# A change to a kernel

A Trainium2 kernel in raw Bass. Each change is traced through the code before it is run; then its result is given, and at the end why.

## The inputs

From the reference program:

~~~python
D_MODEL = 1024
BATCH = 1
SEQ = 256
DEPTH = 1
CTX_LEN = 256
GRID_W = 64
EPS = 1e-6
HG_HEADS = 4
HG_DK = 128
HG_DV = 128
HG_KDIM = HG_HEADS * HG_DK
HG_WIDTH = HG_HEADS * HG_DV
CHUNK = 32
HY_WIDTH = 512
HY_SHORT = 3
HY_EMB = 33
HY_FILTER_HIDDEN = 64
HY_FILTER_SCALE = 0.05
HY_DECAY_TARGET = 1e-2
HY_FAST_PCT = 0.3
HY_SLOW_PCT = 1.5
SPLIT_POINTS = (HG_KDIM, 2 * HG_KDIM, 3 * HG_KDIM, 3 * HG_KDIM + HG_WIDTH,
                3 * HG_KDIM + 2 * HG_WIDTH, 3 * HG_KDIM + 2 * HG_WIDTH + 3 * HY_WIDTH)
IN_WIDTH = 3 * HG_KDIM + 2 * HG_WIDTH + 3 * HY_WIDTH + 2 * D_MODEL
N_GROUPS = 4
EXPERTS_PER_GROUP = 8
TOP_K = 2
D_EXPERT = 512
F32 = jnp.float32
DEPTH_2 = 2
N_RET_HEADS = 4
RET_HEAD_DIM = 128
N_GLA_HEADS = 4
GLA_KEY_DIM = 64
GLA_VAL_DIM = 128
GLA_GATE_RANK = 16
GLA_GATE_NORM = 16.0
D_FF = 4 * D_MODEL
CHUNK_2 = 64
ROPE_BASE = 10000.0
LN2 = 0.6931471805599453
RET_W = N_RET_HEADS * RET_HEAD_DIM
GLA_K = N_GLA_HEADS * GLA_KEY_DIM
MIX_W = RET_W + GLA_V
def setup_inputs(seed=0):
    out = dict(first_inputs(seed))
    for name, value in second_inputs(seed + 1).items():
        if name != "x":
            out[name + "_2"] = value
    return out
def setup_inputs(seed=0):
    import zlib
    import numpy as np
    out = dict(_drawn_inputs(seed))
    spreads = {}
    factors = {'ctx': 8.0,
     'c_ctx': 8.0,
     'ada_b': 3.046,
     'norm1_g': 3.208,
     'hgrn_lb': 4.907,
     'hgrn_norm_g': 6.71,
     'hy_conv_b': 8.0,
     'hy_filt_b1': 3.816,
     'hy_filt_freq1': 5.273,
     'hy_filt_freq2': 6.138,
     'moe_router_g_b': 28.287,
     'moe_router_e_b': 24.729,
     'norm1_g_2': 4.085,
     'gla_gate_b_2': 3.722,
     'gla_norm_g_2': 8.0,
     'norm2_g_2': 4.344,
     'final_g_2': 2.712,
     'norm2_g': 2.979}
    for name, (base, spread) in spreads.items():
        noise = np.random.default_rng([zlib.crc32(name.encode()), seed]).standard_normal(out[name].shape)
        drawn = base * np.exp(spread * noise) if base else spread * noise
        out[name] = jnp.asarray(drawn.astype(out[name].dtype))
    for name, factor in factors.items():
        out[name] = (out[name] * factor).astype(out[name].dtype)
    return out
~~~

## The kernel

This version passes the check below. Parts that the changes do not touch are left out, as marked.

~~~python
from contextlib import ExitStack
import numpy as np
import concourse.bass as bass
from concourse import mybir
F32 = mybir.dt.float32
F32R = mybir.dt.float32r
BF16 = mybir.dt.bfloat16
I32 = mybir.dt.int32
ALU = mybir.AluOpType
ACT = mybir.ActivationFunctionType
AX = mybir.AxisListType
P = 128
D = 1024
KT = D // P
L = 256
# ... lines 16 to 18 left out
HG_H, HG_D, HG_C = 4, 128, 32
# ... lines 20 to 23 left out
FT = FE // P
# ... lines 25 to 117 left out
def build(nc, T, out):
    ctx = ExitStack()
    with ctx:
# ... lines 121 to 123 left out
        def S(name):
            if name not in sems:
                sems[name] = ctx.enter_context(nc.semaphore(name))
            return sems[name]
# ... lines 128 to 134 left out
        RS = sb("RS", [P, 2 * L])
        lbc = sb("lbc", [P, 40])
        npass = sb("npass", [1, 8], I32)
        mrow = [sb("mod_rows", [P, 512])[:, :], RS[:, :]]
        et = sb("chunk_decay", [P, 64])
        AR = 25600
        with ExitStack() as once:
# ... lines 142 to 145 left out
            H = shared("H", [P, KT, 2 * L])
# ... lines 147 to 151 left out
        ps = [ctx.enter_context(nc.psum_tensor(f"bank{b}", [P, 512], F32))[:, :] for b in range(8)]
# ... lines 153 to 158 left out
        def vec(name, a=0, n=1):
            lo = VOFF[name][0] + a
            return vecs[:, lo:lo + n]
        def A(off, n):
            assert off + n <= AR, (off, n)
            return ar[:, off:off + n]
        def AR3(off, a, b):
            return ar_r[:, off:off + a * b].rearrange("p (a b) -> p a b", a=a)
        def A3(off, a, b):
            return A(off, a * b).rearrange("p (a b) -> p a b", a=a)
        ADA1, WIN, MERGE, MOE = 0, 4, 36, 40
# ... lines 170 to 174 left out
        END = MLP1 + 16
        WIN_ORDER = [1, 0, 3, 2, 4, 5, 6, 7, 8, 9, 10, 11]
# ... lines 177 to 183 stand in the diff
            return w[bass.ds(a, n), :].rearrange("(k p) n -> p k n", p=P)
        def slot(n):
# ... lines 186 to 190 left out
        def as_cols(n, w=512, slot=slot):
            return slot(n)[:, 0:KT * w].rearrange("p (k n) -> p k n", k=KT)
# ... lines 193 to 195 left out
        def eslot(c):
            s = c % MRING
            return ring[s][:, :] if s < RING else H[:, :, :].rearrange("p k n -> p (k n)") if s == 4 else A(E5, 4096)
        def by_blocks(row, half):
# ... lines 200 to 206 stand in the diff
        def _(sp):
            def load(n, src, dst, loop=None):
# ... lines 209 to 211 left out
            for n in range(RING):
                load(n, cols(T["ada_w"], n * 512, 512), as_cols(n))
# ... lines 214 to 220 stand in the diff
            load(MERGE, rows(T["w_proj_a"], 0, 512), as_rows(MERGE))
            load(MERGE + 1, rows(T["w_proj_b"], 0, 512), as_rows(MERGE + 1))
            for j in range(2):
                n = MERGE + 2 + j
                load(n, cols(T["w_out"], j * 512, 512), as_cols(n))
            def expert(c, name, e, turns=None):
# ... lines 227 to 230 left out
                elif c == 5 and turns is None:
                    sp.wait_ge(S("phase"), 4 * (PHASES.index("merged") + 1))
# ... lines 233 to 264 left out
            for l, first, mlp in ((0, L0, MLP0), (1, L1, MLP1)):
# ... lines 266 to 270 left out
                with sp.Fori(0, 4) as i:
                    n = mlp
                    per = 8 if l == 0 else 4
                    for h in range(2):
                        load(n, cols(T["w_mlp1_2"][l], (i * 2 + h) * 512, 512), as_cols(n), i * per)
                        n += 1
                        if l == 0:
                            for a in range(2):
                                load(n, cols(T["ada_w_2"][1], (i * 4 + h * 2 + a) * ADA_COLS, ADA_COLS), as_cols(n, ADA_COLS), i * per)
# ... lines 280 to 286 left out
            sp.wait_ge(S("phase"), 4 * len(PHASES))
            sp.wait_ge(out_sem, 16 * 4)
        Qt = A3(0, HG_H, L)
        Vn = A3(1024, 4, 512)
        Gt = A3(3072, HG_H, L)
        K2 = [A3(4096 + 4096 * d, HG_H, 2 * L) for d in range(2)]
        L2 = [A3(6144 + 4096 * d, HG_H, 2 * L) for d in range(2)]
# ... lines 294 to 301 stand in the diff
        f_tab, f_dec = A(15360 + 2048, 1024), A3(15360 + 3072, 2, 512)
        f_z, f_w1, f_w2, f_w3 = A(19456, L), A(19712, 64), A(19776, 64), A(19840, 1024)
        f_h1, f_h2, f_t = A(20864, L), A(21120, L), A(21376, L)
        f_fw = A3(15360, 2, 512)
        f_inv0 = A(16384, 1024)
# ... lines 307 to 313 stand in the diff
        OSQ = A3(1024, HG_H, L)
        ORS = A3(2048, HG_H, L)
        GL = A3(4096, 16, L)
        CV = A3(8192, 12, L)
# ... lines 318 to 401 left out
        def phase_end(eng, name, wait=True):
            eng.drain().then_inc(S("phase"), 1)
            if wait:
                eng.wait_ge(S("phase"), 4 * (PHASES.index(name) + 1))
# ... lines 406 to 412 left out
        def _(pe):
            pend = [0]
            tiles = [0]
            def mm(o, l, r, start=True, stop=True, inc=None):
                ins = nc.tensor.matmul(o, l, r, start=start, stop=stop, skip_group_check=True)
                if inc is not None:
                    ins.then_inc(S(inc), 1)
                elif pend[0]:
                    ins.then_inc(used, pend[0])
                    pend[0] = 0
                return ins
# ... lines 424 to 427 left out
            def tr(o, i, inc=None):
                ins = nc.tensor.transpose(o, i, ident)
                if inc is not None:
                    ins.then_inc(S(inc), 1)
            def flush():
                if pend[0]:
                    pe.drain().then_inc(used, pend[0])
                    pend[0] = 0
            def chunk_in(n, turns=0):
                pe.wait_ge(full[n % RING], arrived(n) + turns)
            def chunk_used(slots=1):
                flush()
                pend[0] = slots
            def tile_bank(nb=4):
                t = tiles[0]
                tiles[0] += 1
                if t >= 4:
                    pe.wait_ge(S("tile_free"), t - 3)
# ... lines 446 to 449 left out
            def ada(n, g, bank, v=0, V=1, ncols=512, turns=0, blk=1):
                o = ps[bank]
                chunk_in(n, turns)
                if v == 0:
                    pe.wait_ge(S("ada_out"), g + 1)
                for k in range(KT):
                    q, w = 32 * (k % 4), 14 + 16 * k - 2 * v
                    mm(o[q:q + 32, 0:ncols], silc[blk][:, w:w + 32], as_cols(n, ncols)[:, k, :], v == 0 and k < 4, v == V - 1 and k >= 4,
                       inc="ada_rows" if v == V - 1 and k == KT - 1 else None)
                chunk_used()
            def ada_turn(g, bank, row, V=1, ncols=512):
                pe.wait_ge(S("ada_rows_out"), g + 1)
                m = ncols // P
                for t in range(m):
                    mm(ps[bank][:, 2 * V * t:2 * V * (t + 1)], mrow[row][:, t * P:(t + 1) * P], fold[:, 0:2 * V],
                       inc="ada_turned" if t == m - 1 else None)
            def filters(d):
                for tb in range(2):
                    mm(ps[1 + tb], f_h2[0:64, tb * P:(tb + 1) * P], f_w3[0:64, d * 512:(d + 1) * 512], inc="filt_mm" if tb else None)
            def spectrum(d):
                pe.wait_ge(S("filt_dec"), d + 1)
                for ft in range(4):
# ... lines 472 to 474 left out
                    for tb in range(2):
                        tab = f_fw if d == 0 else f_tab.rearrange("p (a b) -> p a b", a=2)
                        mm(o, tab[:, tb, ft * P:(ft + 1) * P], f_nat[:, tb, :], d == 0 and tb == 0, d == 1 and tb == 1,
                           inc="filt_mm" if d and tb else None)
# ... lines 479 to 504 left out
            for j, c in enumerate(WIN_ORDER[:8]):
# ... lines 506 to 527 left out
                                "tile_done" if k == KT - 1 else None)
                    pe.wait_ge(S("filt_sin"), 2 + 2)
                for nt in range(2 if j == 0 else 0, 4):
                    o = tile_bank()
                    t = slice(nt * P, (nt + 1) * P)
                    for k in range(KT):
                        done = "tile_done" if k == KT - 1 else None
# ... lines 535 to 538 left out
                        else:
                            mm(o[:, 0:L], as_cols(n)[:, k, t], HX[:, k, :], k == 0, k == KT - 1, done)
                    turn_rows(nt)
                chunk_used()
                for i in BEHIND[j]:
                    n += 1
                    ada(n, 4 + i // 8, 6 + i // 8, i % 8, 8, blk=i // 8)
            flush()
            phase_end(pe, "projected")
            def gate_tile(j, nt):
                n = win(j)
                chunk_in(n)
                o = tile_bank()
# ... lines 552 to 561 stand in the diff
                        tr(ps[hh][:, j * P:(j + 1) * P], KC[d][:, h, tb * P:(tb + 1) * P], "turned" if j == 3 else None)
                pe.wait_ge(S("ke_ready"), d + 1)
                for hh in range(2):
                    for j in range(4):
# ... lines 566 to 583 stand in the diff
                    if bi:
                        pe.wait_ge(S("states_out"), 8 * d + 5)
                    for j in range(4):
                        r = slice(32 * j, 32 * j + 32)
                        for h in range(HG_H):
                            mm(ps[j][:, h * P:(h + 1) * P], KEN[r, tb * 4 + h, :], Vn[r, tb, h * P:(h + 1) * P],
                               inc="updates" if (j, h) == (3, 3) else None)
                    if bi == 0:
                        pe.wait_ge(S("masked"), 2 * d + 2)
# ... lines 593 to 614 stand in the diff
            def spectrum_half(f):
                if f:
                    pe.wait_ge(S("y_spec"), 1)
                for part in range(2):
# ... lines 619 to 629 stand in the diff
            pe.wait_ge(S("tables_in"), 32)
            pe.wait_ge(S("uv_ready"), 1)
            for tb in range(2):
                for c in range(HYT):
                    tr(ps[4 + tb][:, c * P:(c + 1) * P], UV[:, c, tb * P:(tb + 1) * P], "tokens_turned" if c == 3 else None)
# ... lines 635 to 641 stand in the diff
                gate_tile(11, nt)
            spectrum_half(1)
# ... lines 644 to 650 stand in the diff
                for ft in range(4):
                    mm(ps[4 + c // 2][:, (c % 2) * L:(c % 2) * L + L], YF[:, ft, c * P:(c + 1) * P], HINV[:, ft, :], ft == 0, ft == 3,
                       "y_time" if (c, ft) == (3, 3) else None)
            ada_turn(6, 6, 0, 4)
            phase_end(pe, "hyena")
            chunk_in(MERGE)
            chunk_in(MERGE + 1)
            for nt in range(KT):
                o = ps[nt % 4]
                if nt >= 4:
                    pe.wait_ge(S("merged"), nt - 3)
# ... lines 662 to 667 left out
            pe.wait_ge(S("merged"), 8)
# ... lines 669 to 776 left out
            with pe.If(more > 0):
                pe.drain().then_inc(S("over_begun"), 1)
                with pe.Fori(0, more) as q:
                    with pe.Fori(0, NX) as e:
# ... lines 781 to 785 left out
                        for m in range(2):
                            for nt in range(FT):
                                for k in range(KT):
                                    mm(ps[5][:, m * 256 + nt * CAP:m * 256 + (nt + 1) * CAP], as_cols(m)[:, k, nt * P:(nt + 1) * P],
                                       HG[:, k * CAP:(k + 1) * CAP], k == 0, k == KT - 1,
                                       inc="over_gate_up" if (nt, k, m) == (FT - 1, KT - 1, 1) else None)
# ... lines 792 to 794 left out
                        for nb in range(2):
                            for k in range(FT):
                                mm(ps[6 + nb][0:CAP, :], HID[:, k, :], as_rows(2)[:, k, nb * 512:(nb + 1) * 512], k == 0, k == FT - 1,
                                   inc="over_down" if (nb, k) == (1, FT - 1) else None)
                        pe.wait_ge(S("over_out"), g + 1)
                        for tb in range(TB):
                            for nb in range(2):
                                mm(ps[2 * tb + nb], SWT[0:CAP, tb * P:(tb + 1) * P], YS[0:CAP, nb * 512:(nb + 1) * 512], False, False,
                                   inc="over_begun" if (tb, nb) == (1, 1) else None)
# ... lines 804 to 818 left out
            for l, first, mlp in ((0, L0, MLP0), (1, L1, MLP1)):
                W = 2 * L if l == 0 else L
                for j in range(7):
# ... lines 822 to 833 left out
                                    "tile_done" if k == KT - 1 else None)
# ... lines 835 to 840 left out
                                    "tile_done" if k == KT - 1 else None)
# ... lines 842 to 848 left out
                                    "tile_done" if k == KT - 1 else None)
                    chunk_used(2)
                    if j == 2:
                        flush()
                        pe.wait_ge(S("b2_in"), 16 * (4 + l))
                        pe.wait_ge(S("tile_free"), tiles[0] - 4)
                        for m, M in enumerate((RQ, RK)):
                            for h in range(RT_H):
                                mm(ps[4 + m * 2 + h // 2][:, (h % 2) * L:(h % 2 + 1) * L], PERM, M[:, h, 0:L],
                                   inc="swapped" if h % 2 else None)
# ... lines 859 to 864 left out
                        "tile_done" if k == KT - 1 else None)
# ... lines 866 to 872 left out
                def scores(h, side):
# ... lines 874 to 1005 left out
                def mlp_pair(i):
                    n = mlp
                    turns = i * (32 if l == 0 else 16)
                    for u in range(2):
# ... lines 1010 to 1033 left out
                        for nt, ks in [(t, (0, 1, 2)) for t in range(3)] + [(t, (3,)) for t in range(3)] + [(t, (0, 1, 2, 3)) for t in range(3, KT)]:
                            if ks[0] == 0:
                                pe.wait_ge(S("mlp_bank_free"), 66 * l + (j * 8 + nt - 1 if nt >= 4 or not (isinstance(i, int) and j == 0) else 2))
                            if nt == 0:
                                pe.wait_ge(S("hid_out"), 32 * l + j * 4 + ks[-1] + 1)
# ... lines 1039 to 1057 left out
        def _(act):
            A_ = nc.scalar.activation
            own = [0]
            tiles = [0]
            done = [0]
            def link(ins):
                own[0] += 1
                ins.then_inc(S("act_own"), 1)
                act.wait_ge(S("act_own"), own[0])
# ... lines 1067 to 1071 left out
            def mean_root(call, N, bank=6, o=RS):
                act.wait_ge(S("sum_ready"), call + 1)
                link(A_(o[:, 0:N], ps[bank][:, 0:N], ACT.Ln, bias=vec("eps")))
                A_(o[:, 0:N], o[:, 0:N], ACT.Exp, scale=-0.5).then_inc(S("rms_ready"), 1)
# ... lines 1076 to 1085 left out
            def tile():
                t = tiles[0]
                tiles[0] += 1
                act.wait_ge(S("tile_done"), t + 1)
                return ps[(t + 1) % 4]
            def take(o, i, f=ACT.Copy, **kw):
                A_(o, i, f, **kw).then_inc(S("tile_free"), 1)
            def ada_rows(g, bank, row, ncols=512):
                act.wait_ge(S("ada_rows"), g + 1)
                A_(mrow[row][:, 0:ncols], ps[bank][:, 0:ncols], ACT.Copy).then_inc(S("ada_rows_out"), 1)
            act.wait_ge(S("vecs_in"), 16)
            act.wait_ge(S("ada_out"), 1)
# ... lines 1098 to 1112 left out
            A_(lbc[:, 8:24], lbc[:, 8:24], ACT.Exp).then_inc(S("lb_exp"), 1)
            for i in range(1, 4):
                ada_rows(i, 6 + i % 2, i % 2)
            for k in range(KT):
                done[0] += 2
                act.wait_ge(S("scaled"), done[0])
                A_(Hp[:, k, 0:L], H[:, k, 0:L], ACT.Identity, bias=mod[:, 0, k, 0:1])
                A_(HX[:, k, :], H[:, k, 0:L], ACT.Identity, bias=mod[:, 0, k, 0:1]).then_inc(S("normed"), 1)
                A_(Hp[:, k, L:2 * L], H[:, k, L:2 * L], ACT.Identity, bias=mod[:, 0, k, 1:2]).then_inc(S("normed"), 1)
# ... lines 1122 to 1125 left out
            phase_end(act, "filters")
            def gate_log(d):
                for h in range(HG_H):
                    i = A_(L2[d][:, h, :], L2[d][:, h, :], ACT.Ln, scale=lbc[:, 32 + 4 * d + h:33 + 4 * d + h],
                           bias=lbc[:, 24 + 4 * d + h:25 + 4 * d + h])
# ... lines 1131 to 1148 stand in the diff
                    o = tile()
                    if c == 0:
                        take(Qt[:, nt, :], o[:, 0:L])
                    elif c in (1, 2):
                        d = c - 1
                        A_(K2[d][:, nt, :], o[:, :], ACT.Sigmoid, scale=-1.0)
                        take(L2[d][:, nt, :], o[:, :], ACT.Sigmoid)
                    elif c == 3:
                        take(Vn[:, nt, :], o[:, :])
                    elif c == 4:
                        take(Gt[:, nt, :], o[:, 0:L], ACT.Silu)
                    else:
                        take(HYt[:, (c - 5) * 4 + nt, :], o[:, 0:L])
                if c in (1, 2):
                    d = c - 1
                    tables()
                    act.wait_ge(S("tile_free"), tiles[0])
# ... lines 1166 to 1168 left out
                if j == 7:
                    ada_rows(5, 7, 1)
# ... lines 1171 to 1187 stand in the diff
                i = A_(OSQ[:, 2 * b:2 * b + 2, :], v, ACT.Square)
            i.then_inc(S("o_squares"), 1)
            act.wait_ge(S("o_sum"), 1)
            for b in range(2):
# ... lines 1192 to 1202 stand in the diff
                A_(UN[:, tb, :], ps[4 + tb][:, :], ACT.Copy).then_inc(S("un_ready"), 1)
            gate_tiles(10, 2)
            gate_tiles(12, 4)
            ada_rows(6, 6, 0)
            phase_end(act, "hyena")
# ... lines 1208 to 1211 left out
            phase_end(act, "merged")
# ... lines 1213 to 1223 left out
            for i in range(2):
                act.wait_ge(S("rt_arg"), i + 1)
                o = RT[:, 16:24] if i == 0 else RT[:, 200:202]
                A_(o, o, ACT.Exp).then_inc(S("rt_exp"), 1)
# ... lines 1228 to 1233 left out
            def expert(i, u):
# ... lines 1235 to 1241 left out
                for nb in range(2):
                    act.wait_ge(S("down"), 2 * e + nb + 1)
                    A_(YSh[:, nb * 512:(nb + 1) * 512], ps[6 + nb][:, :], ACT.Copy, scale=WSL).then_inc(S("ys_high"), 1)
            act.wait_ge(S("sum_ready"), 3)
            link(A_(RS[:, L:2 * L], ps[6][:, 0:L], ACT.Ln, bias=vec("eps")))
            A_(RS[:, L:2 * L], RS[:, L:2 * L], ACT.Exp, scale=-0.5).then_inc(S("rms_ready"), 1)
# ... lines 1248 to 1281 left out
            A_(RS[:, 0:L], RS[:, 0:L], ACT.Exp, scale=-0.5).then_inc(S("rms_ready"), 1)
            link(A_(RS1, RS1, ACT.Ln))
            A_(RS1, RS1, ACT.Exp, scale=-0.5).then_inc(S("rms_ready"), 1)
            shifted(1, 0, (0,), Hh)
            for l in range(LAYERS):
# ... lines 1287 to 1290 left out
                def head_exps(h):
                    act.wait_ge(S("r_arg"), 3 * (l * RT_H + h) + 3)
                    A_(Wd[h % 3], Wd[h % 3], ACT.Exp)
                    A_(RQD[h % 3], RQD[h % 3], ACT.Exp).then_inc(S("r_exp"), 1)
                lg = lgam[:, 0:8]
                link(A_(lg, vec("decay", l * 8, 8), ACT.Exp))
                A_(lg, lg, ACT.Ln, scale=-1.0, bias=vec("one")).then_inc(S("lgam"), 1)
# ... lines 1298 to 1322 left out
                A_(lgam[:, 8:24], lgam[:, 8:24], ACT.Exp).then_inc(S("col_exp"), 1)
# ... lines 1324 to 1341 left out
                def gate_soft(d):
# ... lines 1343 to 1345 left out
                    A_(GLg[d], GLg[d], ACT.Ln, bias=vec("one")).then_inc(S("g_soft"), 1)
                def end_exp(d):
                    act.wait_ge(S("g_arg"), 2 * l + d + 1)
                    A_(GKE[d], GKE[d], ACT.Exp, scale=1.0 / 16).then_inc(S("g_exp"), 1)
                def gate_exps(d):
                    link(A_(GKM[d], GT1[d], ACT.Exp, scale=-1.0 / 16))
                    A_(GQM[d], GT1[d], ACT.Exp, scale=1.0 / 16).then_inc(S("g_exp"), 1)
                    end = P - 1 if d == 0 else 0
                    link(A_(GEND[d], GLg[d].rearrange("p t (c k) -> p (t c) k", k=P)[:, :, end], ACT.Exp, scale=1.0 / 16))
                    A_(GQD[d], GLg[d], ACT.Exp, scale=1.0 / 16).then_inc(S("g_exp"), 1)
# ... lines 1356 to 1448 left out
        def _(pool):
# ... lines 1450 to 1463 left out
            for j in range(2):
                n = win(j)
# ... lines 1466 to 1468 left out
                for a in range(2):
                    s = slice(2048 * a, 2048 * (a + 1))
                    G.tensor_copy(W0h[j][:, s], slot(n)[:, s]).then_inc(S("pool_ready"), 1)
# ... lines 1472 to 1481 stand in the diff
            bring(X[:, :, L:2 * L], tall(T["ctx_2"]), "b2_in")
            bring(mtab, T["moe"], "tables_in")
            bring(WR, tall(T["wr"]), "tables_in")
            phase_end(pool, "merged")
            for tb in range(TB):
                pool.wait_ge(S("h_natural"), 4 + tb + 1)
                i = G.tensor_tensor(HB[:, 2, tb, :], HN[:, tb, :], HB[:, 1, tb, :], ALU.subtract)
# ... lines 1489 to 1497 left out
            G.tensor_tensor(low(L0), slot(L0), low(L0 + 1).bitcast(F32), ALU.subtract).then_inc(full[(L0 + 1) % RING], 16)
# ... lines 1499 to 1501 left out
            for l in range(LAYERS):
                bring(GUP[0:32, :, :], T["gup"][l].rearrange("d r n -> r d n"), "b2_in")
                if l:
# ... lines 1505 to 1511 left out
                    pool.wait_ge(S("tile_done"), 48 + 29 + 8)
# ... lines 1513 to 1537 left out
                def low_w1(i, u):
                    n = mlp_chunks(l, u, 0, i)[0]
                    for a in range(2):
                        s = slice(2048 * a, 2048 * (a + 1))
                        pool.wait_ge(S("w_high"), 24 * l + (i * 2 + u) * 3 + a + 1)
                        G.tensor_tensor(low(n)[:, s], slot(n)[:, s], W1h[:, s].bitcast(F32), ALU.subtract).then_inc(S("w1_split"), 1)
# ... lines 1544 to 1560 left out
        def _(dve):
# ... lines 1562 to 1564 left out
            def link(ins):
                own[0] += 1
                ins.then_inc(S("dve_own"), 1)
                dve.wait_ge(S("dve_own"), own[0])
            def bc(ap, shape):
                return ap.broadcast_to(shape)
            def take_chunk(b, g, bank, c0, V=1, ncols=512):
                dve.wait_ge(S("ada_turned"), g + 1)
# ... lines 1573 to 1575 left out
                nc.vector.tensor_tensor(mod[:, b, bass.ds(c0, V_), :].rearrange("p (v t) s -> p v t s", v=V),
                                        ps[bank][:, 0:2 * V_].rearrange("p (t v s) -> p v t s", t=m, v=V),
                                        bc(vecs[:, bass.ds(c0 + lo, V_)].rearrange("p (v t) -> p v t", v=V).unsqueeze(3), [P, V, m, 2]), ALU.add)\
                    .then_inc(S("ada_out"), 1)
# ... lines 1580 to 1584 left out
            def scale(b, which, k, s, root=RS):
# ... lines 1586 to 1610 left out
            i.then_inc(S("ada_out"), 1)
            dve.drain().then_inc(S("ada_out"), 1)
# ... lines 1613 to 1615 left out
            V.tensor_tensor(lbc[:, 16:24], vec("lb", 8, 8), lbc[:, 0:8], ALU.subtract).then_inc(S("lb_arg"), 1)
# ... lines 1617 to 1638 left out
            def split_first(j):
# ... lines 1640 to 1642 left out
                V.tensor_tensor(low(n), slot(n), W0h[j % 2].bitcast(F32), ALU.subtract).then_inc(S("w_split"), 1)
# ... lines 1644 to 1651 left out
            dve.wait_ge(S("ada_out"), 2 + 4)
# ... lines 1653 to 1659 left out
            phase_end(dve, "filters")
            def scan_prep(d):
                dve.wait_ge(S("lf_ready"), d + 1)
                for h in range(HG_H):
# ... lines 1664 to 1670 stand in the diff
                    else:
# ... lines 1672 to 1721 stand in the diff
                    dve.wait_ge(S("states_out"), 8 * d + n + 1)
# ... lines 1723 to 1736 stand in the diff
            link(V.scalar_tensor_tensor(OS, OS, vec("hg_g"), Gt, ALU.mult, ALU.mult))
            for f in range(2):
# ... lines 1739 to 1744 left out
                V.tensor_tensor(YF[:, f, :], YF[:, f, :], UT[:, 0, :], ALU.subtract)
# ... lines 1746 to 1751 left out
            for c in range(HYT):
                i = V.scalar_tensor_tensor(UV[:, c, :], UV[:, c, :], vec("hy_d", c), ps[4 + c // 2][:, (c % 2) * L:(c % 2 + 1) * L],
# ... lines 1754 to 1757 left out
            dve.wait_ge(S("ada_out"), 2 + 7)
# ... lines 1759 to 1763 left out
            for nt in range(KT):
# ... lines 1765 to 1768 left out
                V.tensor_tensor(MIX[:, nt, :], MIX[:, nt, :], MT[:, nt, :], ALU.add).then_inc(S("merged"), 1)
# ... lines 1770 to 1778 left out
            for b in range(4):
                dve.wait_ge(S("h_natural"), b + 1)
                V.tensor_tensor(by_blocks(HN[:, b // 2, :], b % 2), ps[b][:, :].rearrange("t (p k) -> t k p", k=KT),
                                by_blocks(HB[:, 0, b // 2, :], b % 2), ALU.subtract).then_inc(S("h_rest"), 1)
# ... lines 1783 to 1797 left out
            V.tensor_tensor(r3(16, 4), gl_, bc(gm, [P, TB, NG]), ALU.subtract).then_inc(S("rt_arg"), 1)
# ... lines 1799 to 1813 left out
            V.tensor_tensor(ex, m2, m1, ALU.subtract).then_inc(S("rt_arg"), 1)
# ... lines 1815 to 1931 left out
            for l in range(LAYERS):
# ... lines 1933 to 1950 left out
                dve.wait_ge(S("tile_free"), 48 + 29 * l + 12)
# ... lines 1952 to 1960 left out
                def head_prep(h):
# ... lines 1962 to 1970 left out
                    V.tensor_tensor(RQD[h % 3], RQD[h % 3], bc(RQ[:, h, 0:L].unsqueeze(1), [P, 2, L]), ALU.mult).then_inc(S("r_prep"), 1)
# ... lines 1972 to 1994 left out
                def gate_args(d):
                    v = by_chunk(GLg[d])
                    mid, end = (63, 127) if d == 0 else (64, 0)
                    V.tensor_tensor(by_chunk(GT1[d]), v, bc(v[:, :, mid:mid + 1], [P, 8, P]), ALU.subtract)
                    V.tensor_tensor(by_chunk(GKE[d]), bc(v[:, :, end:end + 1], [P, 8, P]), v, ALU.subtract).then_inc(S("g_arg"), 1)
# ... lines 2000 to 2010 left out
                def gate_masks(d):
                    dve.wait_ge(S("gsc_clear"), 2 * l + d + 1)
                    for ch in range(nx):
                        dve.wait_ge(S("g_scores"), (0, 4, 8, 10)[2 * l + d] + (ch | 1) + 1)
# ... lines 2015 to 2078 left out
                def mlp_pair(i):
                    for u in range(2):
# ... lines 2081 to 2083 left out
                        V.tensor_tensor(low(n), slot(n), W2h.bitcast(F32), ALU.subtract).then_inc(S("w_split"), 1)
                        for t in range(KT):
                            dve.wait_ge(S("mlp_mm"), 64 * l + (i * 2 + u) * 8 + t + 1)
                            add(t, ps[MLP_BANK[t % 4]], 40).then_inc(S("mlp_bank_free"), 1)
                            if (l, u, t) == (0, 1, 4):
                                take_chunk(2, 7 + i, 7, i * 12, 4, ADA_COLS)
                                if closing:
                                    dve.wait_ge(S("ada_out"), 2 + 11)
# ... lines 2092 to 2105 left out
            for k in range(KT):
                V.scalar_tensor_tensor(X[:, k, 0:L], X[:, k, 0:L], vec("fin2", k), RS[:, 0:L], ALU.mult, ALU.mult).then_inc(S("finished"), 1)
# ... lines 2108 to 2112 left out
    I = {k: np.asarray(v) for k, v in inputs.items()}
# ... lines 2114 to 2159 left out
~~~

## The check

Each version is built for the chip and then run in the instruction-level simulator with its race detector on. The run must end, and the outputs must be finite and agree with the reference within bounds. A version can fail by a data race, a semaphore race, a deadlock, NaN or inf, wrong values, a read of memory that it has not written, or a refusal by the build. The simulator fills memory that was never written with NaN and refuses most reads of bytes that still belong to an earlier tile.

## Change 1, to the kernel above

~~~diff
--- before.py
+++ after.py
@@ -177,7 +177,8 @@
         BEHIND = [[0]] + [[2 * j - 1, 2 * j] for j in range(1, 7)] + [[13, 14, 15]]
         ADA_COLS = 384
         def win(j):
-            return WIN + j + BEHIND[j][0] if j < 8 else WIN + 24 + 2 * (j - 8)
+            return WIN + j + BEHIND[j][0] if j < 8 else WIN + (24, 25, 28, 30)[j - 8]
+        GATE_ADA = [WIN + 26, WIN + 27, WIN + 29, WIN + 31]
         def cols(w, a, n):
             return w[:, bass.ds(a, n)].rearrange("(k p) n -> p k n", p=P)
         def rows(w, a, n):
@@ -200,7 +201,7 @@
             return row.rearrange("t (k p) -> t k p", k=KT)[:, :, half * 64:(half + 1) * 64]
         def earrived(c, turns=0):
             return 16 * (c // MRING + 1 + (MOE // RING if c % MRING < RING else 0)) + turns
-        PHASES = ["filters", "projected", "scan_f", "scan_b", "hyena", "merged", "experts",
+        PHASES = ["filters", "projected", "scan_b", "hyena", "merged", "experts",
                   "l0_in", "l0_att", "l0_out", "l0_mlp", "l1_in", "l1_att", "l1_out", "l1_mlp"]
         block = ctx.enter_context(nc.Block())
         @block.sync
@@ -214,7 +215,7 @@
             for j in range(12):
                 n = win(j)
                 load(n, cols(T["w_in"], WIN_ORDER[j] * 512, 512), as_cols(n))
-                for i in BEHIND[j] if j < 8 else [8 + j]:
+                for i in BEHIND[j] if j < 8 else ([], [16, 17], [18], [19])[j - 8]:
                     n += 1
                     src = cols(T["ada_w"], (4 + i) * 512, 512) if i < 8 else cols(T["ada_w_2"][0], (i - 8) * 512, 512)
                     load(n, src, as_cols(n))
@@ -294,8 +295,11 @@
         KX, KC = [k[:, :, 0:L] for k in K2], [k[:, :, L:2 * L] for k in K2]
         LX, LC = [k[:, :, 0:L] for k in L2], [k[:, :, L:2 * L] for k in L2]
         HYt = A3(12288, 12, L)
-        QM, KM, QD = A3(15360, HG_H, L), A3(16384, HG_H, L), A3(17408, HG_H, L)
-        SC = A3(18432, 8, P)
+        Hw = H[:, :, :].rearrange("p k n -> p (k n)")
+        QM, KM, QD = [[A3(off, HG_H, L), Hw[:, h:h + 1024].rearrange("p (a b) -> p a b", a=HG_H)]
+                      for off, h in ((15360, 0), (16384, 1024), (17408, 2048))]
+        SC = [A3(18432, 8, P), Hw[:, 3072:4096].rearrange("p (a b) -> p a b", a=8)]
+        ED = [et[:, 32 * d:32 * d + 32].rearrange("p (h c) -> p h c", h=4) for d in range(2)]
         KEN, KDN = A3(19456, 8, P), A3(20480, 8, P)
         ST = A3(21504, 4, 512)
         KS = A3(23552, 4, 512)
@@ -307,7 +311,7 @@
         f_nat = A3(21632, 2, 512)
         RS0 = A(22656, 2 * L)
         Hp = AR3(12288, KT, 2 * L)
-        hmask = H[:, 0, 0:2 * P].bitcast(I32).rearrange("p (a b) -> p a b", a=2)
+        hmask = mrow[0][:, 0:2 * P].bitcast(I32).rearrange("p (a b) -> p a b", a=2)
         HX = X[:, :, L:2 * L]
         W0h = [ar_r[:, 8192:12288], ar_r[:, 18432:22528]]
         OS = A3(0, HG_H, L)
@@ -552,10 +556,20 @@
                 for k in range(KT):
                     mm(o[:, 0:L], as_cols(n)[:, k, nt * P:(nt + 1) * P], HX[:, k, :], k == 0, k == KT - 1,
                        "tile_done" if k == KT - 1 else None)
+            def gate_part(j, nt, ks):
+                if ks[0] == 0:
+                    tiles[0] += 1
+                    if nt >= 2:
+                        pe.wait_ge(S("tile_free"), tiles[0] - 2)
+                for k in ks:
+                    mm(ps[6 + nt % 2][:, 0:L], as_cols(win(j))[:, k, nt * P:(nt + 1) * P], HX[:, k, :],
+                       k == 0, k == KT - 1, "tile_done" if k == KT - 1 else None)
             for b in (4, 5):
-                mm(ps[b], SC[:, 0, :], SC[:, 0:4, :], True, False)
+                mm(ps[b], SC[0][:, 0, :], SC[0][:, 0:4, :], True, False)
             for d in range(2):
                 pe.wait_ge(S("kd_ready"), d + 1)
+                if d:
+                    pe.wait_ge(S("states_out"), 8)
                 for hh in range(2):
                     for j in range(4):
                         tb, h = hh, j
@@ -566,18 +580,21 @@
                         tr(ps[2 + hh][:, j * P:(j + 1) * P], KX[d][:, j, hh * P:(hh + 1) * P], "turned" if j == 3 else None)
                 if d == 0:
                     ada_turn(5, 7, 1, 8)
+                    pe.wait_ge(S("qm_ready"), 2)
+                    pe.wait_ge(S("ada_out"), 2 + 6)
+                else:
+                    pe.wait_ge(S("tile_free"), tiles[0])
+                for tb in range(2):
+                    for h in range(HG_H):
+                        mm(ps[6 + tb][:, h * P:(h + 1) * P], KM[d][:, h, tb * P:(tb + 1) * P], QM[d][:, h, tb * P:(tb + 1) * P],
+                           inc="scores" if h == 3 else None)
                 pe.wait_ge(S("turned_out"), 4 * d + 2)
                 for h in range(HG_H):
                     for tb in range(2):
                         mm(ps[0][:, h * P:(h + 1) * P], KDN[:, tb * 4 + h, :], Vn[:, 2 + tb, h * P:(h + 1) * P], tb == 0, tb == 1,
                            "ctx_state" if (h, tb) == (3, 1) else None)
-                pe.wait_ge(S("qm_ready"), d + 1)
+                chunk_in(win(8 + d))
                 pe.wait_ge(S("turned_out"), 4 * d + 4)
-                pe.wait_ge(S("ada_out"), 2 + 6)
-                for tb in range(2):
-                    for h in range(HG_H):
-                        mm(ps[6 + tb][:, h * P:(h + 1) * P], KM[:, h, tb * P:(tb + 1) * P], QM[:, h, tb * P:(tb + 1) * P],
-                           inc="scores" if h == 3 else None)
                 pe.wait_ge(S("states_out"), 8 * d + 1)
                 for bi in range(2):
                     tb = bi if d == 0 else 1 - bi
@@ -593,22 +610,20 @@
                         for h in range(HG_H):
                             for tb2 in range(2):
                                 mm(ps[4 + h // 2][:, (h % 2) * L + tb2 * P:(h % 2) * L + (tb2 + 1) * P],
-                                   Vn[:, tb2, h * P:(h + 1) * P], SC[:, tb2 * 4 + h, :], False, False)
+                                   Vn[:, tb2, h * P:(h + 1) * P], SC[d][:, tb2 * 4 + h, :], False, False)
                     for c in range(4):
                         n = 4 * bi + c
                         ch = n if d == 0 else 7 - n
                         pe.wait_ge(S("states_out"), 8 * d + n + 1)
                         for h in range(HG_H):
                             mm(ps[4 + h // 2][:, (h % 2) * L + ch * 32:(h % 2) * L + ch * 32 + 32],
-                               ST[:, n % 4, h * P:(h + 1) * P], QD[:, h, ch * 32:ch * 32 + 32], False, False,
+                               ST[:, n % 4, h * P:(h + 1) * P], QD[d][:, h, ch * 32:ch * 32 + 32], False, False,
                                "inter" if h == 3 else None)
-                phase_end(pe, "scan_f" if d == 0 else "scan_b")
-                if d == 0:
-                    for nt in range(4):
-                        gate_tile(8, nt)
-                    chunk_used()
-                    flush()
-                    pe.wait_ge(S("tile_free"), tiles[0])
+                        gate_part(8 + d, n // 2, range(4 * (n % 2), 4 * (n % 2) + 4))
+                chunk_used()
+            flush()
+            phase_end(pe, "scan_b")
+            ada(GATE_ADA[0], 6, 6, 0, 4)
             pe.wait_ge(S("o_squares"), 1)
             for b in range(2):
                 mm(ps[4 + b], ones, OSQ[:, 2 * b:2 * b + 2, :], inc="o_sum" if b else None)
@@ -619,11 +634,7 @@
                     for tb in range(2):
                         ft = f + 2 * part
                         mm(ps[4 + part], HFW[:, tb, ft * P:(ft + 1) * P], UN[:, tb, :], tb == 0, tb == 1, "u_spec" if part and tb else None)
-            ada(win(8) + 1, 6, 6, 0, 4)
-            for nt in range(4):
-                gate_tile(9, nt)
-            chunk_used()
-            ada(win(9) + 1, 6, 6, 1, 4)
+            ada(GATE_ADA[1], 6, 6, 1, 4)
             for nt in range(2):
                 gate_tile(10, nt)
             pe.wait_ge(S("o_inverse"), 1)
@@ -635,7 +646,7 @@
             for nt in range(2, 4):
                 gate_tile(10, nt)
             chunk_used()
-            ada(win(10) + 1, 6, 6, 2, 4)
+            ada(GATE_ADA[2], 6, 6, 2, 4)
             pe.wait_ge(S("un_ready"), 2)
             spectrum_half(0)
             for nt in range(2):
@@ -644,7 +655,7 @@
             for nt in range(2, 4):
                 gate_tile(11, nt)
             chunk_used()
-            ada(win(11) + 1, 6, 6, 3, 4)
+            ada(GATE_ADA[3], 6, 6, 3, 4)
             flush()
             pe.wait_ge(S("y_spec"), 2)
             for c in range(HYT):
@@ -1131,18 +1142,15 @@
                 i.then_inc(S("lf_ready"), 1)
             def scan_exps(d):
                 act.wait_ge(S("ctx_arg"), d + 1)
-                A_(KM, KM, ACT.Exp).then_inc(S("ctx_exp"), 1)
-                if d:
-                    for nt in range(2, 4):
-                        take(GL[:, nt, :], tile()[:, 0:L])
+                A_(KM[d], KM[d], ACT.Exp).then_inc(S("ctx_exp"), 1)
                 act.wait_ge(S("hg_arg"), d + 1)
-                A_(KM, QM, ACT.Exp, scale=-1.0)
-                A_(QM, QM, ACT.Exp)
-                A_(QD, QD, ACT.Exp).then_inc(S("hg_exp"), 1)
+                A_(KM[d], QM[d], ACT.Exp, scale=-1.0)
+                A_(QM[d], QM[d], ACT.Exp)
+                A_(QD[d], QD[d], ACT.Exp).then_inc(S("hg_exp"), 1)
                 act.wait_ge(S("ke_ready"), d + 1)
-                A_(QD, LX[d], ACT.Exp)
+                A_(QD[d], LX[d], ACT.Exp)
                 end = HG_C - 1 if d == 0 else 0
-                A_(et[:, 0:32].rearrange("p (h c) -> p h c", h=4), LX[d].rearrange("p h (c k) -> p h c k", k=HG_C)[:, :, :, end], ACT.Exp)\
+                A_(ED[d], LX[d].rearrange("p h (c k) -> p h c k", k=HG_C)[:, :, :, end], ACT.Exp)\
                     .then_inc(S("hg_exp2"), 1)
             for j, c in enumerate(WIN_ORDER[:8]):
                 for nt in range(4):
@@ -1171,17 +1179,18 @@
                 if c == 4:
                     tables()
                     scan_exps(0)
+                if c == 5:
+                    scan_exps(1)
             phase_end(act, "projected")
             for d in range(2):
-                if d == 1:
-                    for nt in range(2):
-                        take(GL[:, nt, :], tile()[:, 0:L])
-                    scan_exps(1)
                 for j in range(4):
                     act.wait_ge(S("turned"), 4 * d + j + 1)
                     o = (KDN, KEN)[j // 2][:, (j % 2) * 4:(j % 2) * 4 + 4, :]
                     A_(o, ps[j][:, :].rearrange("p (a b) -> p a b", a=4), ACT.Copy).then_inc(S("turned_out"), 1)
-                phase_end(act, "scan_f" if d == 0 else "scan_b")
+                for nt in range(4):
+                    tile()
+                    take(GL[:, 4 * d + nt, :], ps[6 + nt % 2][:, 0:L])
+            phase_end(act, "scan_b")
             for b in range(2):
                 v = ps[4 + b][:, :].rearrange("p (a b) -> p a b", a=2)
                 A_(OS[:, 2 * b:2 * b + 2, :], v, ACT.Copy)
@@ -1192,11 +1201,10 @@
                 v = ps[4 + b][:, :].rearrange("p (a b) -> p a b", a=2)
                 i = rsqrt(ORS[:, 2 * b:2 * b + 2, :], v, HG_D)
             i.then_inc(S("o_inverse"), 1)
-            A_(GL[:, 0:4, :], GL[:, 0:4, :], ACT.Sigmoid)
+            A_(GL[:, 0:8, :], GL[:, 0:8, :], ACT.Sigmoid)
             def gate_tiles(a, n):
                 for nt in range(a, a + n):
                     take(GL[:, nt, :], tile()[:, 0:L], ACT.Sigmoid)
-            gate_tiles(4, 4)
             gate_tiles(8, 2)
             for tb in range(2):
                 act.wait_ge(S("tokens_turned"), tb + 1)
@@ -1472,10 +1480,9 @@
                     pool.wait_ge(S("pool_ready"), 4 * j + 2 * a + 1)
                     G.tensor_tensor(low(n)[:, s], slot(n)[:, s], W0h[j][:, s].bitcast(F32), ALU.subtract).then_inc(S("pool_ready"), 1)
             phase_end(pool, "filters")
-            pool.wait_ge(S("tile_done"), 16)
+            pool.wait_ge(S("ada_turned"), 5)
             bring(hmask, T["hg_mask"].rearrange("p (a b) -> p a b", a=2), "x_in")
-            for name in ("projected", "scan_f"):
-                phase_end(pool, name)
+            phase_end(pool, "projected")
             phase_end(pool, "scan_b")
             bring(A(15360, 2048), T["hy"][:, 0:2048], "tables_in")
             phase_end(pool, "hyena")
@@ -1664,7 +1671,7 @@
                     V.tensor_scalar(K2[d][:, h, :], K2[d][:, h, :], lbc[:, 32 + 4 * d + h:33 + 4 * d + h], None, ALU.mult)
                 one = bc(ones[:, 0:1], [P, L])
                 for h in range(HG_H):
-                    lc, o, lx = LC[d][:, h, :], KM[:, h, :], LX[d][:, h, :]
+                    lc, o, lx = LC[d][:, h, :], KM[d][:, h, :], LX[d][:, h, :]
                     if d == 0:
                         V.tensor_tensor_scan(o[:, ::-1], one, lc[:, ::-1], 0.0, ALU.mult, ALU.add)
                         i = V.tensor_tensor_scan(lx, r32[0], lx, 0.0, ALU.mult, ALU.add)
@@ -1672,50 +1679,52 @@
                         V.tensor_tensor_scan(o, one, lc, 0.0, ALU.mult, ALU.add)
                         i = V.tensor_tensor_scan(lx[:, ::-1], r32[1][:, ::-1], lx[:, ::-1], 0.0, ALU.mult, ALU.add)
                 link(i)
-                V.tensor_tensor(KM, KM, LC[d], ALU.subtract).then_inc(S("ctx_arg"), 1)
+                V.tensor_tensor(KM[d], KM[d], LC[d], ALU.subtract).then_inc(S("ctx_arg"), 1)
                 v = lambda a: a.rearrange("p h (c k) -> p h c k", k=HG_C)
                 mid, end = (16, 31) if d == 0 else (15, 0)
                 for h in range(HG_H):
                     B = LX[d][:, h, :].rearrange("p (c k) -> p c k", k=HG_C)
                     m = bc(B[:, :, mid:mid + 1], [P, 8, HG_C])
                     e = bc(B[:, :, end:end + 1], [P, 8, HG_C])
-                    V.tensor_tensor(QM[:, h, :].rearrange("p (c k) -> p c k", k=HG_C), B, m, ALU.subtract)
-                    i = V.tensor_tensor(QD[:, h, :].rearrange("p (c k) -> p c k", k=HG_C), e, B, ALU.subtract)
+                    V.tensor_tensor(QM[d][:, h, :].rearrange("p (c k) -> p c k", k=HG_C), B, m, ALU.subtract)
+                    i = V.tensor_tensor(QD[d][:, h, :].rearrange("p (c k) -> p c k", k=HG_C), e, B, ALU.subtract)
                 link(i)
                 dve.wait_ge(S("ctx_exp"), d + 1)
-                V.tensor_tensor(KC[d], KC[d], KM, ALU.mult).then_inc(S("kd_ready"), 1)
+                V.tensor_tensor(KC[d], KC[d], KM[d], ALU.mult).then_inc(S("kd_ready"), 1)
                 dve.wait_ge(S("kd_ready"), d + 1)
                 dve.drain().then_inc(S("hg_arg"), 1)
                 dve.wait_ge(S("hg_exp"), d + 1)
-                V.tensor_tensor(KM, KM, KX[d], ALU.mult)
-                V.tensor_tensor(QM, QM, Qt, ALU.mult).then_inc(S("qm_ready"), 1)
+                V.tensor_tensor(KM[d], KM[d], KX[d], ALU.mult)
+                V.tensor_tensor(QM[d], QM[d], Qt, ALU.mult).then_inc(S("qm_ready"), 1)
                 dve.wait_ge(S("qm_ready"), d + 1)
-                V.tensor_tensor(KX[d], KX[d], QD, ALU.mult).then_inc(S("ke_ready"), 1)
+                V.tensor_tensor(KX[d], KX[d], QD[d], ALU.mult).then_inc(S("ke_ready"), 1)
                 dve.wait_ge(S("hg_exp2"), d + 1)
-                link(V.tensor_tensor(QD, QD, Qt, ALU.mult))
+                link(V.tensor_tensor(QD[d], QD[d], Qt, ALU.mult))
             for j in range(8):
                 if j in (1, 2):
                     dve.wait_ge(S("tile_done"), 4 * j)
                     split_first(j + 1)
                 if j == 4:
                     dve.wait_ge(S("tile_done"), 16)
-                    scan_prep(0)
-                    link(V.memset(SC, 0.0))
+                    for d in range(2):
+                        scan_prep(d)
+                        link(V.memset(SC[d], 0.0))
             take_chunk(0, 4, 6, 16, 8)
             phase_end(dve, "projected")
+            def convolve(i):
+                link(V.tensor_scalar(CV[:, i, :], HYt[:, i, :], vec("conv_w", 12 + i), vec("conv_b", i), ALU.mult, ALU.add))
+                link(V.scalar_tensor_tensor(CV[:, i, 1:L], HYt[:, i, 0:L - 1], vec("conv_w", i), CV[:, i, 1:L], ALU.mult, ALU.add))
+                link(V.scalar_tensor_tensor(CV[:, i, 0:L - 1], HYt[:, i, 1:L], vec("conv_w", 24 + i), CV[:, i, 0:L - 1], ALU.mult, ALU.add))
             dve.wait_ge(S("x_in"), 16 * 4)
             for d in range(2):
-                if d == 1:
-                    link(V.memset(SC, 0.0))
-                    scan_prep(1)
-                else:
+                if d == 0:
                     take_chunk(1, 5, 7, 0, 8)
+                for tb in range(2):
+                    dve.wait_ge(S("scores"), 2 * d + tb + 1)
+                    V.copy_predicated(SC[d][:, tb * 4:tb * 4 + 4, :], bc(hmask[:, d, :].unsqueeze(1), [P, 4, P]),
+                                      ps[6 + tb][:, :].rearrange("p (a b) -> p a b", a=4)).then_inc(S("masked"), 1)
                 dve.wait_ge(S("ctx_state"), d + 1)
                 V.tensor_copy(ST[:, 0, :], ps[0][:, :]).then_inc(S("states_out"), 1)
-                for tb in range(2):
-                    dve.wait_ge(S("scores"), 2 * d + tb + 1)
-                    V.copy_predicated(SC[:, tb * 4:tb * 4 + 4, :], bc(hmask[:, d, :].unsqueeze(1), [P, 4, P]),
-                                      ps[6 + tb][:, :].rearrange("p (a b) -> p a b", a=4)).then_inc(S("masked"), 1)
                 for n in range(7):
                     ch = n if d == 0 else 7 - n
                     dve.wait_ge(S("updates"), 2 * d + n // 4 + 1)
@@ -1723,14 +1732,13 @@
                     if n + 1 >= 4:
                         dve.wait_ge(S("inter"), 8 * d + n - 2)
                     o, s = [ST[:, k % 4, :].rearrange("p (h v) -> p h v", h=4) for k in (n + 1, n)]
-                    e = et[:, 0:32].rearrange("p (h c) -> p h c", h=4)[:, :, ch:ch + 1]
-                    link(V.tensor_tensor(o, s, bc(e, [P, 4, P]), ALU.mult))
+                    link(V.tensor_tensor(o, s, bc(ED[d][:, :, ch:ch + 1], [P, 4, P]), ALU.mult))
                     V.tensor_tensor(o, o, ps[ch % 4][:, :].rearrange("p (h v) -> p h v", h=4), ALU.add).then_inc(S("states_out"), 1)
-                phase_end(dve, "scan_f" if d == 0 else "scan_b")
-            for i in range(12):
-                link(V.tensor_scalar(CV[:, i, :], HYt[:, i, :], vec("conv_w", 12 + i), vec("conv_b", i), ALU.mult, ALU.add))
-                link(V.scalar_tensor_tensor(CV[:, i, 1:L], HYt[:, i, 0:L - 1], vec("conv_w", i), CV[:, i, 1:L], ALU.mult, ALU.add))
-                link(V.scalar_tensor_tensor(CV[:, i, 0:L - 1], HYt[:, i, 1:L], vec("conv_w", 24 + i), CV[:, i, 0:L - 1], ALU.mult, ALU.add))
+                    if d:
+                        convolve(n)
+            for i in range(7, 12):
+                convolve(i)
+            phase_end(dve, "scan_b")
             V.tensor_tensor(UV, CV[:, 0:4, :], CV[:, 4:8, :], ALU.mult).then_inc(S("uv_ready"), 1)
             dve.wait_ge(S("o_inverse"), 1)
             link(V.tensor_tensor(OS, OS, ORS, ALU.mult))
~~~

### Trace

1. The hunks, in order.
- `win` becomes `WIN + (24, 25, 28, 30)[j - 8]`, and `GATE_ADA` names chunks WIN+26, 27, 29, 31.
- `PHASES` loses "scan_f".
- The loader places ada chunks 16, 17 behind j=9, 18 behind j=10 and 19 behind j=11.
- `QM, KM, QD, SC` become pairs, the second copies in `H`; `ED` splits `et`.
- `hmask` moves from `H` to `mrow[0]`.
- PE: `gate_part` puts gate tiles in banks 6 and 7 inside the scan; scores come earlier; the phase between directions becomes `states_out` 8; the ada calls use `GATE_ADA`.
- ACT: `scan_exps(1)` moves to c == 5; gate takes move inside the scan; one Sigmoid covers GL 0 to 7.
- Pool: the mask load waits for `ada_turned` 5.
- DVE: both `scan_prep` calls run at j == 4; masks precede the state copy; `convolve` is interleaved with d = 1.

2. Chunk numbers. `win(7)` = WIN+7+13 = WIN+20, and its followers are 21, 22, 23. The loader then emits 24 (j=8), 25 (j=9), 26 and 27, 28, 29, 30, 31. MERGE = 36 = WIN+32 follows. PE consumes 24 at d=0, 25 at d=1, then `GATE_ADA[0]` = 26, `GATE_ADA[1]` = 27, gate 10 = 28, 29, gate 11 = 30, 31. The orders agree, so no ring deadlock arises. After d=0, `chunk_used()` leaves `pend` = 1; the first score matmul of d=1 has h = 0 and no `inc`, so it carries the `used` increment. After d=1, `flush()` carries it.

3. Do the pairs in `H` overwrite live data? `H` holds 8*512 = 4096 words: QM[1] 0-1023, KM[1] 1024-2047, QD[1] 2048-3071, SC[1] 3072-4095; they are disjoint. ACT's printed reads of `H` (the `Hp` and `HX` lines) precede "filters". DVE touches the pairs only after `dve.wait_ge(S("tile_done"), 16)`, the same count the pool used before it loaded the mask into `H`. Other `H` readers in left-out lines are not visible, but tiles 1 to 16 are exactly those of c = 1, 0, 3, 2, the last to need the 512-wide `Hp`. The next printed user is `eslot` 4, an expert load; its wait is left out. The last PE read of `H` precedes "scan_b", and the old mask also needed `H` through the d=1 scan, so the live interval does not end in a later phase.

4. Is `mrow[0]` free when the mask lands? Group 4's turn reads row data, and `ada_turned` reaches 5 only after groups 0 to 4 have been turned. Group 5 uses row 1 (`ada_rows(5, 7, 1)`), which is RS. The next row-0 writer is `ada_rows(6, 6, 0)`, after "scan_b", when DVE has finished with `hmask`. Can the pool wait block? DVE's `take_chunk(0, 4, 6, 16, 8)` already waits for the same count before "projected", so PE reaches it without a pool phase. DVE still waits `x_in` 64. The mask slice is 256 words of 512, bitcast to I32; legal.

5. Early direction 1. DVE runs `scan_prep(0)`, then `scan_prep(1)`. The first needs `ctx_exp`, `hg_exp`, `hg_exp2` at 1, given by ACT at j=4; the second needs them at 2, given at j=5. ACT at j=5 waits `ctx_arg` 2, which DVE sets after finishing d=0 without asking PE. PE merely stalls on `tile_free`. `lf_ready` 2 belongs to c=2, which is j=3. No cycle. The ED halves are columns 0-31 and 32-63 of 64. Within ACT, reuse of `QD[d]` follows `ke_ready`, after DVE's read. `r32[1]` is filled in left-out lines; nothing printed makes it later than `r32[0]`.

6. Initial zeroing. `mm(ps[b], SC[0]...)` reads the zeros of SC[0] after "projected". DVE overwrites SC[0] only after `scores` 1, a later PE matmul, and the Trainium skill's TensorE page says matmuls complete in program order. This is ordered, and SC[1] has its own memset before "projected".

7. Banks 6 and 7. At d=0, scores follow `ada_out` 8 (DVE has read bank 7) and "projected" (bank 6). DVE reads both and raises `masked` to 2; PE waits for this before any `gate_part`. With 32 earlier tiles: nt=0 is tile 33 in bank 6, nt=1 is 34 in bank 7, nt=2 makes `tiles` 35 and waits `tile_free` 33, nt=3 waits 34. Before the d=1 scores, PE waits 36; afterwards the same pattern ends at 40. ACT's `tile()` waits 33 to 40 in order and reads `6 + nt % 2`, matching. For n = 0..7, `n // 2` gives nt 0,0,1,1,2,2,3,3 and k ranges 0-3, 4-7; each tile starts at k=0 and ends at k=7. Other matmuls between the halves go to banks 4 and 5 or 0 to 3, so the `first_mm` clearing described on the PSUM page does not touch the partial sums. Later `ada` into bank 6 follows "scan_b".

8. Does losing "scan_f" expose banks 0 to 3, ST, KDN or KEN? `states_out` for d=0 counts one copy and seven updates, 8, so DVE has finished with banks 0 to 3 before the d=1 transposes. ACT's copies of the transposes were awaited by `turned_out` 4. ACT overwrites KDN and KEN only after `turned` 5 to 8, behind every d=0 matmul on PE. DVE writes ST slot 0 after `ctx_state` 2, also behind all d=0 `inter` matmuls; slots 1 to 3 follow it, and slot reuse waits `inter` 8+n-2. In d=1, the middle trip n=3 has ch=4, bank 0; `states_out` 13 then frees banks for bi=1. Closed.

9. Score and mask order against `ctx_state`. PE issues scores before the context matmuls; DVE masks, then copies the state. PE waits `states_out` 8d+1, then `masked` 2d+2. PE issues the scores and the context matmuls before either of these waits, so no deadlock. At d=0 DVE does `take_chunk` first, which PE needs; PE's `ada_turn(5, ...)` precedes that wait.

10. Arena overlaps of moved writes. GL 0-3 is 4096-5119 and GL 4-7 is 5120-6143, within K2[0] (4096-6143). Its last reader is PE's d=0 transposes; ACT writes after `turned` 4 and tile 33. CV[n] for n=0..6 covers 8192-9983, within K2[1] (8192-10239). Is that still being transposed? DVE reaches `convolve(0)` only after `updates` 3, which PE raises after the d=1 transposes. `convolve(7)` to `(11)` cover 9984-11263, reaching L2[1] at 10240; ACT's last reads of LX[1] ended with `hg_exp2` 2. HYt at 12288-15359 is complete at "projected". All three convolve instructions are linked, so DVE's own dependences are waited for.

11. After the scan. The Sigmoid over `GL[:, 0:8, :]` follows ACT's drained phase. Removing `gate_tiles(4, 4)` matches the removed `gate_tile(9, nt)`; the next tile is number 41 on both sides. Bank 6 accumulates ada 26, 27, 29, 31 with v = 0..3, its slices 16 to 19 unchanged. "scan_b" collects four engines at the shortened phase index, pool included.

12. Weighing. No printed line produces an unordered access, a missed count or an early phase. The riskiest new access is `convolve(0)` writing over K2[1] while direction 1 is running; `dve.wait_ge(S("updates"), 2 * d + n // 4 + 1)` closes it. Left over are the unseen users of `H` and `mrow[0]`. The forecast is that the version passes.

Verdict before the run: it passes the check (chance of passing: 85 in 100).

### Result

The version passed the check. It also gave the right result on a Trainium2 chip.

## Why change 1 passed

A near version failed with a data race:

~~~text
PsumBankConflict: PSUM bank conflict (core 0): Activation READ(bank6) and the earlier PE WRITE(bank6) both use PSUM bank 6, partitions 0-31, and nothing orders them: the earlier instruction is PE instruction #808 and engine Activation is only synchronized with PE instructions through #800.
Prior Instruction I-1361 :  PE Matmult out=[dt.float32@bank6_set+256:[[512, 128], [1, 256]]] in=[dt.float32@X_set+1792:[[4096, 128], [1, 256]], dt.float32@ring0_set+1664:[[4096, 128], [1, 128]]] start_tensor_calc=False stop_tensor_calc=False tile_size=(128, 128) tile_position=(0, 0) 
[cut]
~~~

From that version to this one:

~~~diff
--- before.py
+++ after.py
@@ -558,6 +558,10 @@
                        "tile_done" if k == KT - 1 else None)
             def gate_part(j, nt, ks):
+                if ks[0] == 0:
+                    tiles[0] += 1
+                    if nt >= 2:
+                        pe.wait_ge(S("tile_free"), tiles[0] - 2)
                 for k in ks:
-                    mm(ps[6 + nt // 2][:, (nt % 2) * L:(nt % 2 + 1) * L], as_cols(win(j))[:, k, nt * P:(nt + 1) * P], HX[:, k, :],
+                    mm(ps[6 + nt % 2][:, 0:L], as_cols(win(j))[:, k, nt * P:(nt + 1) * P], HX[:, k, :],
                        k == 0, k == KT - 1, "tile_done" if k == KT - 1 else None)
             for b in (4, 5):
@@ -1186,5 +1190,5 @@
                 for nt in range(4):
                     tile()
-                    take(GL[:, 4 * d + nt, :], ps[6 + nt // 2][:, (nt % 2) * L:(nt % 2 + 1) * L])
+                    take(GL[:, 4 * d + nt, :], ps[6 + nt % 2][:, 0:L])
             phase_end(act, "scan_b")
             for b in range(2):
~~~

The place most easily broken is the new use of banks 6 and 7 for gate tiles inside the scan. While ACT empties one tile, PE starts the next. The PSUM page of the Trainium skill decides the case: two engines on the same bank and quadrant collide even at disjoint columns.

The near version put tiles 0 and 1 into the two halves of bank 6 through `ps[6 + nt // 2]` and had no wait on `tile_free` in `gate_part`. The message names bank 6 and a PE write at `bank6_set+256`. Its operands, `X_set+1792` and `ring0_set+1664`, decode to k = 3 and nt = 1. The Activation read is therefore likely the `take` of tile 0, which `tile_done` orders only after tile 0's own matmuls.

Here `ps[6 + nt % 2]` puts neighbouring tiles into different banks. `pe.wait_ge(S("tile_free"), tiles[0] - 2)` holds tile 35 until tile 33 is taken, and tile 36 until 34 is. Between directions, `pe.wait_ge(S("tile_free"), tiles[0])` waits for 36 before the scores reuse both banks. The `masked` wait keeps DVE's reads ahead of the gate tiles.

This version also ran correctly on the chip. No chip run of the near version is given.

The trace in hindsight. The forecast was right. Step 7 decided it: it recounted tiles 33 to 40, their banks and the `tile_free` waits, which are the lines that differ from the near version. Step 12 ranked `convolve(0)` as the riskiest access, and step 10's `updates` 3 does close that one.



Step 3 rested partly on left-out users of `H`, step 4 on the unprinted row of group 4, and step 5 on the unprinted fill of `r32[1]`. The simulator pass settles for the simulator that these left-out lines cause no reported race, and that the reordered ring chunks reach their consumers. The chip run gave the right result as well.

To carry over. When matmul tiles move into PSUM banks that another engine empties meanwhile, check that neighbouring tiles lie in different banks and that each bank's reuse waits for the reader's increment; disjoint columns of one bank are not enough.
